# A change to a kernel

A Trainium2 kernel in Tile. Each change is traced through the code before it is run; then its result is given, and at the end why.

## The inputs

From the reference program:

~~~python
D_MODEL = 1024
BATCH = 1
SEQ = 1024
DEPTH = 1
CHUNK = 64
Q_BLOCK = 128
N_HEADS_A = 8
NOPE_DIM = 64
ROPE_DIM = 32
V_DIM_A = 64
Q_LORA = 384
KV_LORA = 256
N_HEADS_B = 8
HEAD_DIM_B = 64
WIDTH_A = N_HEADS_A * V_DIM_A
WIDTH_B = N_HEADS_B * HEAD_DIM_B
ROPE_THETA = 10000.0
EPS = 1e-6
SPLITS = (Q_LORA, KV_LORA, ROPE_DIM, WIDTH_A, WIDTH_B, WIDTH_B, WIDTH_B,
          N_HEADS_B, WIDTH_B, D_MODEL, D_MODEL)
D_IN = sum(SPLITS)
kernel_name = "hybrid_mla_fox_gated_block"
_drawn_inputs = setup_inputs
def setup_inputs(seed: int = 0) -> dict:
    key = jax.random.key(seed)
    ks = jax.random.split(key, 24)
    f32 = jnp.float32
    nrm = lambda k, shape, s: jax.random.normal(k, shape, f32) * s
    gain = lambda k, n: 1.0 + 0.05 * jax.random.normal(k, (DEPTH, n), f32)
    x = jax.random.normal(ks[0], (BATCH, SEQ, D_MODEL), f32)
    c = jax.random.normal(ks[1], (BATCH, D_MODEL), f32)
    offset = jax.random.randint(ks[2], (BATCH, 1), 0, 4096, dtype=jnp.int32)
    positions = offset + jnp.arange(SEQ, dtype=jnp.int32)[None, :]
    return {
        "x": x,
        "c": c,
        "positions": positions,
        "w_ada": nrm(ks[3], (DEPTH, D_MODEL, 3 * D_MODEL), 0.5 * D_MODEL ** -0.5),
        "b_ada": nrm(ks[4], (DEPTH, 3 * D_MODEL), 0.02),
        "norm_w": gain(ks[5], D_MODEL),
        "w_in": nrm(ks[6], (DEPTH, D_MODEL, D_IN), D_MODEL ** -0.5),
        "b_f": jax.random.uniform(ks[7], (DEPTH, N_HEADS_B), f32, 1.0, 5.0),
        "q_lora_norm_w": gain(ks[8], Q_LORA),
        "kv_lora_norm_w": gain(ks[9], KV_LORA),
        "w_uq": nrm(ks[10], (DEPTH, Q_LORA, N_HEADS_A * (NOPE_DIM + ROPE_DIM)), Q_LORA ** -0.5),
        "w_ukv": nrm(ks[11], (DEPTH, KV_LORA, N_HEADS_A * (NOPE_DIM + V_DIM_A)), KV_LORA ** -0.5),
        "qn_nope_a": gain(ks[12], NOPE_DIM),
        "qn_rope_a": gain(ks[13], ROPE_DIM),
        "kn_nope_a": gain(ks[14], NOPE_DIM),
        "kn_rope_a": gain(ks[15], ROPE_DIM),
        "qn_b": gain(ks[16], HEAD_DIM_B),
        "kn_b": gain(ks[17], HEAD_DIM_B),
        "w_branch_a": nrm(ks[18], (DEPTH, WIDTH_A, D_MODEL), WIDTH_A ** -0.5),
        "w_branch_b": nrm(ks[19], (DEPTH, WIDTH_B, D_MODEL), WIDTH_B ** -0.5),
        "w_out": nrm(ks[20], (DEPTH, D_MODEL, D_MODEL), D_MODEL ** -0.5),
    }
def setup_inputs(seed=0):
    import zlib
    import numpy as np
    out = dict(_drawn_inputs(seed))
    spreads = {}
    factors = {'b_ada': 5.072,
     'norm_w': 4.421,
     'q_lora_norm_w': 8.0,
     'kv_lora_norm_w': 8.0,
     'w_uq': 3.202,
     'qn_nope_a': 8.0,
     'qn_rope_a': 8.0,
     'kn_nope_a': 8.0,
     'kn_rope_a': 8.0,
     'qn_b': 8.0,
     'kn_b': 8.0}
    for name, (base, spread) in spreads.items():
        noise = np.random.default_rng([zlib.crc32(name.encode()), seed]).standard_normal(out[name].shape)
        drawn = base * np.exp(spread * noise) if base else spread * noise
        out[name] = __import__('jax').numpy.asarray(drawn.astype(out[name].dtype))
    for name, factor in factors.items():
        out[name] = (out[name] * factor).astype(out[name].dtype)
    return out
~~~

## The kernel

This version passes the check below. Parts that the changes do not touch are left out, as marked.

~~~python
from collections import deque
from contextlib import ExitStack
import numpy as np
import concourse.bass as bass
import concourse.bacc as bacc
import concourse.tile as tile
from concourse import mybir
from concourse.bass_utils import run_bass_kernel_spmd
F32 = mybir.dt.float32
F32R = mybir.dt.float32r
BF16 = mybir.dt.bfloat16
I32 = mybir.dt.int32
# ... lines 13 to 16 left out
P = 128
S = 1024
D = 1024
KT = 8
ST = 8
H = 8
NL = 6
# ... lines 24 to 26 left out
def _two_pi_parts(bits=7, n=5):
    rest, out = 2.0 * np.pi, []
    for _ in range(n):
# ... lines 30 to 32 left out
        out.append(float(c))
        rest -= c
    return out
class Slots:
    def __init__(self, pool, prefix, count, width):
        self.prefix, self.width, self.n = prefix, width, 0
        self.free, self.held, self.pools = deque(), {}, {}
        self.add(pool, count)
    def add(self, pool, count):
        for _ in range(count):
            tag = f"{self.prefix}{len(self.pools)}"
            self.pools[tag] = pool
            self.free.append(tag)
    def get(self, shape, dtype, name):
        if not self.free:
            raise RuntimeError(f"no slot for {name}: {[str(t.tensor.name) if hasattr(t, "tensor") else tag for t, tag in self.held.values()]}")
        tag = self.free.popleft()
        n = int(np.prod(shape[1:]))
        self.n += 1
        t = self.pools[tag].tile([P, self.width], dtype, tag=tag, name=f"{name}_{tag}_{self.n}")[0:shape[0], 0:n]
        if len(shape) == 3:
            t = t.rearrange("p (a b) -> p a b", a=shape[1])
        elif len(shape) == 4:
            t = t.rearrange("p (a b c) -> p a b c", a=shape[1], b=shape[2])
        self.held[id(t)] = (t, tag)
        return t
    def put(self, *tiles):
        for t in tiles:
            self.free.append(self.held.pop(id(t))[1])
class Net:
# ... lines 63 to 67 left out
    def rsqrt(self, ssq, n, count, tag, between=iter(())):
        nc, pool = self.nc, self.sp
        v, y, a = (pool.tile([P, 32], F32, tag=f"rs_{q}", name=f"{q}_{tag}", bufs=2)[:, 0:n] for q in "vya")
        nc.vector.tensor_scalar(out=v, in0=ssq, scalar1=1.0 / count, scalar2=EPS, op0=ALU.mult, op1=ALU.add)
        nc.vector.tensor_scalar(out=y.bitcast(I32), in0=v.bitcast(I32), scalar1=-0.5, scalar2=float(0x5F3759DF),
                                op0=ALU.mult, op1=ALU.add)
        for _ in range(3):
            next(between, None)
            nc.vector.scalar_tensor_tensor(out=a, in0=y, scalar=-0.5, in1=y, op0=ALU.mult, op1=ALU.mult)
            next(between, None)
# ... lines 78 to 80 left out
    def load_w(self, src, shape, name):
        raw = self.U.get(shape, F32, f"raw_{name}")
        self.nc.sync.dma_start(raw, src)
        return raw
    def split(self, raw, name, scale=None, engine=None):
        nc = self.nc
        engine = engine or nc.vector
        shape = list(raw.shape)
        hi = self.U.get(shape, F32R, f"hi_{name}")
        lo = self.U.get(shape, F32R, f"lo_{name}")
        step = 1 if scale is not None else (shape[1] + 1) // 2
        for a in range(0, shape[1], step):
            ks = slice(a, min(a + step, shape[1]))
            if scale is None:
                nc.scalar.copy(hi[:, ks], raw[:, ks])
                engine.tensor_tensor(out=lo[:, ks], in0=raw[:, ks], in1=hi[:, ks].bitcast(F32), op=ALU.subtract)
            else:
                nc.scalar.activation(hi[:, a], raw[:, a], AF.Copy, scale=scale[:, a:a + 1])
                nc.vector.scalar_tensor_tensor(out=lo[:, a], in0=raw[:, a], scalar=scale[:, a:a + 1],
                                               in1=hi[:, a].bitcast(F32), op0=ALU.mult, op1=ALU.subtract)
        self.U.put(raw)
        return hi, lo
# ... lines 103 to 110 left out
    def transpose(self, out, in_):
        self.pe_time += 107.0
        self.nc.tensor.transpose(out=out, in_=in_, identity=self.ident)
# ... lines 114 to 116 left out
    def fill_to(self, t):
        while self.fill is not None and self.pe_time < t and self.pe_time >= self.fill_from:
            r = next(self.fill, None)
            if r is None:
                self.fill = None
            elif r:
                self.fill_from = self.pe_time + (r if len(self.fbanks) == 1 else 0.0)
    def consts(self):
        nc, t, U = self.nc, self.t, self.U
# ... lines 126 to 139 left out
        self.lq = v[:, 32:35]
# ... lines 141 to 145 left out
        self.bf_row = v[:, 41:49]
        self.b_gate = v[:, 49:57]
        self.b1 = cp.tile([P, KT], F32, name="b1")
# ... lines 149 to 158 left out
    def rope_tables(self):
# ... lines 160 to 192 left out
        for nm, w in (("q", wqs), ("k", wk)):
            tab = Hs.get([P, 2, 256], F32, f"tab{nm}")
            self.tabs.append(tab)
# ... lines 196 to 202 left out
            tabs.append((C, Sn))
        self.tab_q, self.tab_k = tabs
        Hs.put(w1, w2, self.misc_raw)
    def phase0(self):
        nc, t, U, Hs = self.nc, self.t, self.U, self.Hs
        hi, lo = self.hT_hi, self.hT_lo
        xT = self.xT
        xs, wada, cqw = {}, {}, []
# ... lines 211 to 218 left out
        def load_cq(gi):
            cqw.append(self.load_w(t["w_cq"][:, 2 * gi:2 * gi + 2], [P, 2, 424], f"cq{gi}"))
# ... lines 221 to 230 left out
        ssq = self.sp.tile([P, ST], F32, name="xssq")
        def square(st):
            junk = Hs.get([P, 512], F32, f"junk{st}")
            nc.scalar.activation(junk.bitcast(BF16), xs[st], AF.Square, accum_out=ssq[:, st:st + 1])
            Hs.put(junk)
        def scale(pair, between=iter(())):
            a, b = pair
            r = self.rsqrt(ssq[:, a:b + 1], 2, D, f"x{a}", between)
            nc.gpsimd.tensor_scalar(out=xs[a], in0=xs[a], scalar1=r[:, 0:1], scalar2=0.0, op0=ALU.mult, op1=ALU.add)
            nc.vector.tensor_scalar(out=xs[b], in0=xs[b], scalar1=r[:, 1:2], scalar2=None, op0=ALU.mult)
        def warm(n, src):
            for _ in range(n):
                self.transpose(self.warm_bank[:, 0:P], src[:, 0:P])
        pts = {}
        def turn(st, wide):
            if wide:
                pt = self.bank("s", f"xt{st}")
                halves = [pt[:, 0:512], pt[:, 512:1024]]
# ... lines 249 to 251 left out
            for k in range(KT):
# ... lines 253 to 255 left out
        def evac(st, engines):
            cols = slice(st * P, (st + 1) * P)
            for j, e in enumerate(engines):
                src = pts[st][j].rearrange("p (k c) -> p k c", k=4)
                (nc.scalar.copy if e == "a" else nc.vector.tensor_copy)(xT[:, 4 * j:4 * j + 4, cols], src)
# ... lines 261 to 270 left out
        def ada_v(kt):
            w = wada[kt]
            for i, rc in enumerate(shares(kt)[0]):
                x, acc = w[rc // 4][:, rc % 4], parts[kt][:, 0]
                if i == 0:
                    nc.vector.tensor_scalar(out=acc, in0=x, scalar1=col(rc), scalar2=None, op0=ALU.mult)
                else:
                    nc.vector.scalar_tensor_tensor(out=acc, in0=x, scalar=col(rc), in1=acc, op0=ALU.mult, op1=ALU.add)
                yield
        def ada_s(kt):
            w = wada[kt]
            ws = lambda rc: w[rc // 4][:, rc % 4]
            v, sc, pl, _ = shares(kt)
            if v:
                parts[kt] = Hs.get([P, 2, 256], F32, f"acc{kt}")
            for rc in sc:
                nc.scalar.activation(ws(rc), ws(rc), AF.Copy, scale=col(rc))
            for rc in pl:
                nc.gpsimd.tensor_scalar(out=ws(rc), in0=ws(rc), scalar1=col(rc), scalar2=0.0, op0=ALU.mult, op1=ALU.add)
            if len(sc) == 4:
                pair = w[0][:, 2:4]
                nc.gpsimd.tensor_tensor(out=pair, in0=pair, in1=w[1][:, 0:2], op=ALU.add)
            for rc in (sc[1:2] if len(sc) == 4 else sc[1:]) + pl:
                nc.gpsimd.tensor_tensor(out=ws(sc[0]), in0=ws(sc[0]), in1=ws(rc), op=ALU.add)
        def ada_sum(kt, pas=None, rcs=None):
            w = wada[kt]
            v, sc, _, pe = shares(kt)
            if pas is None:
                pa = self.bank("t", f"pada{kt}")
                pas = pa[:, 0:64], pa[:, 64:128]
            pe = pe if rcs is None else rcs
            end = not pe or pe[-1] == shares(kt)[3][-1]
            for j in range(2):
                cs = slice(j * P, (j + 1) * P)
                ops = [(w[rc // 4][:, rc % 4, cs], col(rc).broadcast_to([P, 64])) for rc in pe]
                if v and end:
                    ops.append((parts[kt][:, 0, cs], ones))
                if sc and end:
                    ops.append((w[sc[0] // 4][:, sc[0] % 4, cs], ones))
                for i, (a, b) in enumerate(ops):
                    self.mm(pas[j], a, b, i == 0 and (rcs is None or pe[0] == shares(kt)[3][0]), end and i == len(ops) - 1)
            if not end:
                return
            nc.vector.tensor_scalar(out=gs[:, kt, 0:1], in0=pas[0][:, 0:1], scalar1=self.b_shift[:, kt:kt + 1], scalar2=None,
                                    op0=ALU.add)
            nc.vector.scalar_tensor_tensor(out=gs[:, kt, 1:2], in0=pas[1][:, 0:1], scalar=self.b1[:, kt:kt + 1],
                                           in1=self.nw[:, kt:kt + 1], op0=ALU.add, op1=ALU.mult)
            wada.pop(kt)
            if v:
                Hs.put(parts.pop(kt))
            U.put(*w)
        def modulate(kt, sts=range(NL)):
            c = slice(sts[0] * P, (sts[-1] + 1) * P)
            nc.vector.tensor_scalar(out=xT[:, kt, c], in0=xT[:, kt, c], scalar1=gs[:, kt, 1:2], scalar2=gs[:, kt, 0:1],
                                    op0=ALU.mult, op1=ALU.add)
            nc.scalar.copy(hi[:, kt, c], xT[:, kt, c])
        def low(kt, sts=range(NL)):
            c = slice(sts[0] * P, (sts[-1] + 1) * P)
            nc.vector.tensor_tensor(out=lo[:, kt, c], in0=xT[:, kt, c], in1=hi[:, kt, c].bitcast(F32), op=ALU.subtract)
        def products(kt, sts=range(NL)):
            wh, wl = self.cqw[kt // 2]
            for a, b in ((hi, wh), (hi, wl), (lo, wh)):
                for st in sts:
                    self.mm(banks[st][:, 0:424], a[:, kt, st * P:(st + 1) * P], b[:, kt % 2],
# ... lines 335 to 348 stand in the diff
        self.warm_bank = self.bank("f", "warm")
        early = range(4)
        run = lambda gen: [None for _ in gen]
        for st in early:
            square(st)
        warm(26, xs[0])
        scale((0, 1))
        turn(1, False)
        turn(0, True)
        evac(1, "aa")
        ada_s(0)
        v = ada_v(0)
        scale((2, 3), v)
        run(v)
        evac(0, "aa")
        pas = self.bank("o", "pada0_0")[:, 0:64], self.bank("f", "pada0_1")[:, 0:64]
        ada_sum(0, pas)
        turn(3, False)
        turn(2, True)
        evac(3, "dd")
        self.cqw.append(cqw[0])
        wh = U.get([P, 2, 424], F32R, "hi_cq0")
        wl = U.get([P, 2, 424], F32R, "lo_cq0")
        nc.scalar.copy(wh, cqw[0])
        square(4)
        evac(2, "aa")
        accs = [self.bank("s", f"cq_s{i}") for i in range(2)]
        modulate(0, early)
        nc.vector.tensor_tensor(out=wl, in0=cqw[0], in1=wh.bitcast(F32), op=ALU.subtract)
        U.put(cqw[0])
        self.cqw[0] = wh, wl
        low(0, early)
        square(5)
        ada_s(1)
        v = ada_v(1)
        next(v)
        scale((4, 5), v)
        run(v)
        banks = [accs[0][:, 0:512], accs[0][:, 512:1024], accs[1][:, 0:512], accs[1][:, 512:1024]]
        products(0, early)
        pas = self.bank("o", "pada1_0")[:, 0:64], self.bank("f", "pada1_1")[:, 0:64]
        ada_sum(1, pas)
        ada_s(2)
        modulate(1, early)
        low(1, early)
        turn(5, False)
# ... lines 395 to 408 stand in the diff
        load_cq(2)
        load(5)
        modulate(2)
# ... lines 412 to 417 stand in the diff
            if 5 <= kt + 3 < KT:
                ada_s(kt + 3)
            if kt + 1 < KT:
                modulate(kt + 1)
            if kt + 4 < KT:
                if kt % 2:
                    load_cq(kt // 2 + 2)
                load(kt + 4)
                if kt == 3:
                    self.kvw = [self.load_w(t["w_ckv"][:, 4 * i:4 * i + 4], [P, 4, 256], f"ckv{i}") for i in range(2)]
                    load_x(6, 7)
            if 5 <= kt + 3 < KT:
                run(ada_v(kt + 3))
            if kt + 1 < KT:
# ... lines 432 to 471 stand in the diff
            if k == n // P - 1:
                self.U.put(*self.lraw.pop((lat, g)))
            yield
    def latents(self):
        nc, t, U = self.nc, self.t, self.U
        hi, lo = self.hT_hi, self.hT_lo
        one = U.get([2 * H, S], F32, "fg_one")
        nc.gpsimd.memset(one, 1.0)
        nc.sync.dma_start(self.bq_d[:, 2:4], one)
        nc.sync.dma_start(self.bk_d[:, 0:2], one)
        U.put(one)
        self.lat = {}
        def places(q, n):
            self.lat[q] = tuple([U.get([P, S], F32R, f"{q}T{e}{k}") for k in range(n)] for e in "hl")
        self.lraw, self.lssq = {}, {}
        self.kr = self.sp.tile([P, ST, 32], F32, name="kr_raw")
        self.z = self.sp.tile([P, H, ST], F32, name="z")
        def cq(st, o):
            sl = slice(st * P, (st + 1) * P)
            for kt in range(KT):
# ... lines 492 to 500 stand in the diff
                accs[st] = self.bank(tag, f"ckv{st}")
            o = accs[st - st % 2][:, st % 2 * 256:st % 2 * 256 + 256]
            sl = slice(st * P, (st + 1) * P)
            for kt in range(KT):
# ... lines 505 to 563 stand in the diff
        next(turns["ckv", 1])
        next(turns["ckv", 1])
    def krope(self):
        nc, sp, Hs = self.nc, self.sp, self.Hs
        work = Hs.get([P, 2, 256], F32, "krw")
        a, b = (work[:, j].rearrange("p (s c) -> p s c", c=32) for j in range(2))
        nc.vector.tensor_tensor(out=a, in0=self.kr, in1=self.kr, op=ALU.mult)
        ssq = sp.tile([P, ST], F32, name="kr_ssq")
        nc.vector.reduce_sum(ssq, a, axis=AX.X)
        r = self.rsqrt(ssq, ST, 32, "kr")
        nc.vector.tensor_tensor(out=self.kr, in0=self.kr, in1=r.unsqueeze(2).broadcast_to([P, ST, 32]), op=ALU.mult)
        C, Sn = self.tab_k
        nc.vector.tensor_tensor(out=a, in0=self.kr, in1=C, op=ALU.mult)
        nc.vector.tensor_tensor(out=b[:, :, 0:16], in0=self.kr[:, :, 16:32], in1=Sn[:, :, 0:16], op=ALU.mult)
        nc.vector.tensor_tensor(out=b[:, :, 16:32], in0=self.kr[:, :, 0:16], in1=Sn[:, :, 16:32], op=ALU.mult)
        nc.vector.tensor_tensor(out=self.kr, in0=a, in1=b, op=ALU.add)
        Hs.put(work)
        Hs.put(self.tabs[1])
    def forget(self):
        nc, t, Hs = self.nc, self.t, self.Hs
        n = H * ST
        z = self.z.rearrange("p h s -> p (h s)")
        work = [Hs.get([P, 512], F32, f"fg{i}") for i in range(3)]
        az, e, u, d, l, m = (work[0][:, 64 * j:64 * j + 64] for j in range(6))
        nc.scalar.activation(az, z, AF.Abs)
        nc.scalar.activation(e, az, AF.Exp, scale=-1.0)
        nc.vector.tensor_scalar(out=u, in0=e, scalar1=1.0, scalar2=None, op0=ALU.add)
        nc.vector.tensor_scalar(out=d, in0=u, scalar1=-1.0, scalar2=None, op0=ALU.add)
        nc.scalar.activation(l, u, AF.Ln)
        yield
        nc.vector.tensor_scalar(out=m, in0=d, scalar1=0.0, scalar2=None, op0=ALU.is_equal)
        nc.vector.tensor_tensor(out=d, in0=d, in1=m, op=ALU.add)
        nc.vector.reciprocal(d, d)
        nc.vector.tensor_tensor(out=l, in0=l, in1=d, op=ALU.mult)
        nc.vector.tensor_tensor(out=l, in0=l, in1=m, op=ALU.add)
        nc.vector.tensor_tensor(out=l, in0=l, in1=e, op=ALU.mult)
        nc.vector.scalar_tensor_tensor(out=l, in0=z, scalar=0.0, in1=l, op0=ALU.min, op1=ALU.subtract)
        yield
        pt = self.bank("t", "fg_pt")
        self.transpose(pt[0:n, 0:P], l)
        lT, cs, cum, tri = (work[1][0:n, P * j:P * j + P] for j in range(4))
        ch, cl, nh, nl = (work[2][0:n, P * j:P * j + P].bitcast(F32R) for j in range(4))
        tri = tri[:, 0:n]
        nc.sync.dma_start(tri, t["tri"])
        nc.vector.tensor_copy(lT, pt[0:n, 0:P])
        nc.vector.tensor_tensor_scan(out=cs, data0=lT, data1=lT, initial=0.0, op0=ALU.add, op1=ALU.bypass)
        yield
        po = self.bank("t", "fg_po")
        self.mm(po[0:n, 0:1], tri, cs[:, P - 1:P], True, True)
        off = self.sp.tile([n, 1], F32, name="fg_off")
        nc.vector.tensor_copy(off, po[0:n, 0:1])
        nc.vector.tensor_scalar(out=cum, in0=cs, scalar1=off, scalar2=None, op0=ALU.add)
        nc.vector.tensor_copy(ch, cum)
        nc.vector.tensor_tensor(out=cl, in0=cum, in1=ch.bitcast(F32), op=ALU.subtract)
        nc.vector.tensor_scalar(out=nh, in0=ch.bitcast(F32), scalar1=-1.0, scalar2=None, op0=ALU.mult)
        nc.vector.tensor_scalar(out=nl, in0=cl.bitcast(F32), scalar1=-1.0, scalar2=None, op0=ALU.mult)
        yield
        bq, bk = self.bq_d, self.bk_d
        for r, src in ((0, ch), (1, cl)):
            nc.sync.dma_start(bq[:, r].rearrange("h (s c) -> h s c", c=P), src.bitcast(F32))
        for r, src in ((2, nh), (3, nl)):
            nc.sync.dma_start(bk[:, r].rearrange("h (s c) -> h s c", c=P), src.bitcast(F32))
        Hs.put(*work)
        yield
    def g2q(self, sp):
        nc, U = self.nc, self.U
        cqh, cql = self.lat["cq"]
        ssq = self.sp.tile([P, 48], F32, tag="qssq", bufs=1, name=f"qssq{sp}")
        s2 = self.sp.tile([P, 32], F32, tag="qss2", bufs=1, name=f"qss2{sp}")
        raws = []
        for e in range(2):
# ... lines 635 to 637 left out
            for i in range(3):
                for k in range(3):
                    self.mm3(q[:, i * 256:(i + 1) * 256], cqh[k][:, sl], cql[k][:, sl],
                             self.uq[i][0][:, k], self.uq[i][1][:, k], k == 0, k == 2)
            raw = U.get([P, 768], F32, f"qraw{st}")
            raws.append(raw)
            nc.scalar.copy(raw, q[:, 0:768])
            nc.scalar.activation(q[:, 0:768], raw, AF.Square)
            nc.vector.reduce_sum(ssq[:, 24 * e:24 * e + 24], q[:, 0:768].rearrange("p (h d) -> p h d", d=32), axis=AX.X)
            if e == 0:
                self.fill_to(self.pe_time + 3000)
        s3 = ssq.rearrange("p (e h) -> p e h", e=2)
# ... lines 650 to 656 left out
        for e in range(2):
            st, raw, r = 2 * sp + e, raws[e], r2[:, 16 * e:16 * e + 16]
            qa = raw.rearrange("p (h d) -> p h d", d=96)
# ... lines 660 to 673 left out
            items.append((self.qa_d[st], qa, (U, raw)))
        self.store(*items)
    def store(self, *items):
        for dst, src, slot in self.pending:
            self.nc.sync.dma_start(dst, src)
            slot[0].put(slot[1])
        self.pending = items
    def g2k(self, sp):
        nc, U = self.nc, self.U
        ckh, ckl = self.lat["ckv"]
        ssq = self.sp.tile([P, 16], F32, tag="kssq", bufs=1, name=f"kssq{sp}")
        raws, items = [], []
        for e in range(2):
# ... lines 687 to 693 left out
            raw = self.Hs.get([P, H, 64], F32, f"kraw{st}")
            raws.append(raw)
            nc.scalar.copy(raw, kv[:, 0:512].rearrange("p (h d) -> p h d", d=64))
            v3 = kv[:, 512:1024].rearrange("p (h d) -> p h d", d=64)
            vhl = U.get([P, H, P], F32R, f"vhl{st}")
            nc.scalar.copy(vhl[:, :, 0:64], v3)
            nc.vector.tensor_tensor(out=vhl[:, :, 64:128], in0=v3, in1=vhl[:, :, 0:64].bitcast(F32), op=ALU.subtract)
            sq = kv[:, 0:512].rearrange("p (h d) -> p h d", d=64)
            nc.scalar.activation(sq, raw, AF.Square)
            nc.vector.reduce_sum(ssq[:, 8 * e:8 * e + 8], sq, axis=AX.X)
            items.append((self.va_d[st], vhl.bitcast(F32), (U, vhl)))
            if e == 0:
                self.fill_to(self.pe_time + 2500)
        r2 = self.rsqrt(ssq, 16, 64, f"g2k_{sp}")
        for e in range(2):
            st, raw, r = 2 * sp + e, raws[e], r2[:, 8 * e:8 * e + 8]
            ka = U.get([P, H, 96], F32, f"ka{st}")
            nc.vector.tensor_tensor(out=ka[:, :, 0:64], in0=raw, in1=r.unsqueeze(2).broadcast_to([P, H, 64]), op=ALU.mult)
            nc.gpsimd.tensor_scalar(out=ka[:, :, 64:96], in0=self.kr[:, st].unsqueeze(1).broadcast_to([P, H, 32]),
                                    scalar1=1.0, scalar2=0.0, op0=ALU.mult, op1=ALU.add)
            self.Hs.put(raw)
            items.append((self.ka_d[st], ka, (U, ka)))
        self.store(*items)
    def g1b(self, hook):
        nc, t, U, Hs = self.nc, self.t, self.U, self.Hs
# ... lines 719 to 723 left out
        yield False
        w[0] = [self.split(x, f"b0_{e}") for e, x in enumerate(w[0])]
        yield False
        self.rows = []
        for ci in range(6):
            kind, half = ci // 2, ci % 2
            for sp in range(4):
                if sp == 0:
                    load(ci + 1)
                if sp in (1, 2) and ci < 5:
                    w[ci + 1][sp - 1] = self.split(w[ci + 1][sp - 1], f"b{ci + 1}_{sp - 1}")
                u = 4 * ci + sp - 9
                for x in self.rows:
                    next(x, None)
                if 0 <= u < 15 and u % 2 == 0:
                    self.rows.append(self.gate_row(u // 2))
                    next(self.rows[-1])
# ... lines 741 to 743 left out
                for i in range(2):
                    st = 2 * sp + i
                    sl = slice(st * P, (st + 1) * P)
                    for kt in range(KT):
                        wh, wl = w[ci][kt // 4]
                        for e, (a, b) in enumerate(((self.hT_hi, wh), (self.hT_hi, wl), (self.hT_lo, wh))):
                            self.mm(acc[:, i * 256:(i + 1) * 256], a[:, kt, sl], b[:, kt % 4],
                                    kt == 0 and e == 0, kt == KT - 1 and e == 2)
                            if e == 2 and kt % 2 and (i, kt) != (1, KT - 1):
                                yield False
                a3 = acc.rearrange("p (g d) -> p g d", d=64)
                if kind == 2:
                    vhl = U.get([P, 8, P], F32R, f"bv{ci}_{sp}")
                    nc.scalar.copy(vhl[:, :, 0:64], a3)
# ... lines 758 to 760 left out
                else:
                    o = Hs.get([P, 8, 64], F32, f"bo{ci}_{sp}")
                    sq = Hs.get([P, 8, 64], F32, f"bsq{ci}_{sp}")
                    nc.scalar.copy(o, a3)
                    nc.scalar.activation(sq, o, AF.Square)
                    if sp == 0:
                        ssq = self.sp.tile([P, 32], F32, tag="bssq", bufs=2, name=f"bssq{ci}")
                        outs = []
                    nc.vector.reduce_sum(ssq[:, 8 * sp:8 * sp + 8], sq, axis=AX.X)
                    Hs.put(sq)
                    self.store_b()
                    outs.append(o)
                    if sp == 3:
                        r = self.rsqrt(ssq, 32, 64, f"b{ci}_{sp}")
                        dst = (self.qb_d, self.kb_d)[kind]
                        items = []
                        for j, o in enumerate(outs):
                            nc.vector.tensor_tensor(out=o, in0=o, op=ALU.mult,
                                                    in1=r[:, 8 * j:8 * j + 8].unsqueeze(2).broadcast_to([P, 8, 64]))
                            items.append((dst[2 * j:2 * j + 2, :, half * 256:half * 256 + 256].rearrange("s p c -> p s c"),
# ... lines 781 to 788 left out
                yield 1000.0
    def store_b(self, *items):
        for dst, src, slot in self.pending_b:
            self.nc.sync.dma_start(dst, src)
            slot[0].put(slot[1])
        self.pending_b = items
    def gate_row(self, ch):
# ... lines 796 to 798 left out
        yield
        yield
        for rc in range(8):
            nc.scalar.activation(w[:, rc], w[:, rc], AF.Copy, scale=self.c_col[:, rc:rc + 1])
            if rc:
                nc.gpsimd.tensor_tensor(out=w[:, 0], in0=w[:, 0], in1=w[:, rc], op=ALU.add)
        yield
        yield
# ... lines 807 to 814 left out
        yield
# ... lines 816 to 819 left out
        yield
# ... lines 821 to 825 left out
    def fillers(self):
        nc, t, U, Hs = self.nc, self.t, self.U, self.Hs
# ... lines 828 to 830 left out
        def load(k):
            if k < len(chunks):
                kind, c = chunks[k]
                src = t["w_t"][c] if kind == "t" else t["w_br"][kind, c]
                w[k] = self.load_w(src, [P, KT, P], f"f{k}")
# ... lines 836 to 845 left out
        def first():
            if 0 in w:
                w[0] = self.split(w[0], "f0")
# ... lines 849 to 851 left out
        yield from self.g1b(first)
        for pos, (k, u) in enumerate(todo):
            kind, c, e, sh = u
            for x in self.rows:
                next(x, None)
            start = pos == 0 or todo[pos - 1][0] != k
            last = pos + 1 == len(todo) or todo[pos + 1][0] != k
            if kind == 0 and start and c == 0:
                while len(self.y) < 4:
                    yield 1000.0
# ... lines 862 to 865 left out
            if (last if kind == "t" else (e, sh) == (0, 1)) and k + 1 < len(chunks):
                w[k + 1] = self.split(w[k + 1], f"f{k + 1}")
# ... lines 868 to 870 left out
            if kind == "t":
                ops = [(a[:, kt], b[:, kt, sl]) for kt in range(KT)
# ... lines 873 to 878 left out
            for i, (a, b) in enumerate(ops):
                self.mm(acc, a, b, i == 0, i == len(ops) - 1)
                if i < len(ops) - 1:
                    yield False
            if kind == "t":
                th = Hs.get([P, 512], F32, f"th{k}{sh}")
                nc.scalar.activation(th, acc, AF.Tanh, scale=0.5)
# ... lines 886 to 893 left out
            else:
# ... lines 895 to 899 left out
                else:
# ... lines 901 to 903 left out
                    nc.scalar.copy(self.hT_hi[:, c, sl], mf)
                    low.append((c, sh))
# ... lines 906 to 923 left out
            yield 1300. if kind == "t" and c < 8 else 1000.
    def w_out_load(self, c):
        self.wo[c] = [self.load_w(self.t["w_out"][c, k], [P, 2, 512], f"wo{c}{k}") for k in range(4)]
    def w_out_split(self, c, k):
        self.wo[c][k] = self.split(self.wo[c][k], f"wo{c}{k}", engine=self.nc.gpsimd)
    def load_y(self, br, k):
        self.y[4 * br + k] = self.load_w((self.ya_d if br == 0 else self.yb_d)[k], [P, S], f"y{br}{k}")
    def split_y(self, br, k):
        self.y[4 * br + k] = self.split(self.y[4 * br + k], f"y{br}{k}")
    def prep_a(self, n):
        nc, U = self.nc, self.U
# ... lines 935 to 937 left out
        for nm, dram, vec in spec:
            src = U.get([P, ST, P], F32, f"{nm}s{n}")
            nc.sync.dma_start(src[:, :, 0:96], dram[:, :, h].rearrange("s p d -> p s d"))
            srcs.append(src)
        yield
        ops = []
        for (nm, dram, vec), src in zip(spec, srcs):
            hi, lo = U.get([P, S], F32R, f"{nm}1_{n}"), U.get([P, S], F32R, f"{nm}2_{n}")
            ops += [hi, lo]
            for g in range(2):
                pt = self.bank("t", f"{nm}t{n}{g}")
                for i in range(4):
                    self.transpose(pt[0:96, i * P:(i + 1) * P], src[:, g * 4 + i, 0:96])
                x = (slice(0, 96), slice(g * 512, (g + 1) * 512))
                nc.scalar.activation(hi[x], pt[0:96], AF.Copy, scale=vec[0:96])
                nc.vector.scalar_tensor_tensor(out=lo[x], in0=pt[0:96], scalar=vec[0:96], in1=hi[x].bitcast(F32),
                                               op0=ALU.mult, op1=ALU.subtract)
                if g == 1:
                    U.put(src)
# ... lines 957 to 960 left out
                yield
    def prep_b(self, n):
        nc, U = self.nc, self.U
# ... lines 964 to 966 left out
        def load(nm, dram):
            src = U.get([P, ST, P], F32, f"{nm}s{n}")
            nc.sync.dma_start(src, dram[:, :, cols].rearrange("s p d -> p s d"))
            return src
# ... lines 971 to 975 left out
        def group(nm, src, vec, g):
            pt = self.bank("t", f"{nm}t{n}{g}")
            for i in range(4):
                self.transpose(pt[:, i * P:(i + 1) * P], src[:, g * 4 + i])
            sl = slice(g * 512, (g + 1) * 512)
            own = (slice(0, 64), slice(64, 128))
            for e in range(2):
                nc.scalar.activation(x1[nm, e][own[e], sl], pt[own[e]], AF.Copy, scale=vec[own[e]])
            for e in range(2):
                hi = x1[nm, e][own[e], sl].bitcast(F32)
                lo, again = (x2[nm, e][0:64, sl], x1[nm, e][own[1 - e], sl])[::1 if nm == "q" else -1]
                nc.vector.scalar_tensor_tensor(out=lo, in0=pt[own[e]], scalar=vec[own[e]], in1=hi,
                                               op0=ALU.mult, op1=ALU.subtract)
                nc.gpsimd.tensor_scalar(out=again, in0=hi, scalar1=1.0, scalar2=0.0, op0=ALU.mult, op1=ALU.add)
            if g == 1:
                U.put(src)
        src = load("q", self.qb_d)
        yield
        operands("q", self.bq_d)
        group("q", src, self.vqb, 0)
        yield
        group("q", src, self.vqb, 1)
        yield
        src = load("k", self.kb_d)
        yield
        operands("k", self.bk_d)
        group("k", src, self.vkb, 0)
# ... lines 1003 to 1006 left out
        yield
        group("k", src, self.vkb, 1)
        yield
# ... lines 1010 to 1013 left out
    def scores(self, n, i):
# ... lines 1015 to 1023 left out
        for pi, (qq, kk) in enumerate(passes):
# ... lines 1025 to 1038 left out
        def finish():
            sm = pa.tile([P, 1], F32, tag="sm", bufs=4, name=f"sm{n}_{i}")
            nc.scalar.activation(p[:, 0:w], sv, AF.Exp, bias=nm, accum_out=sm)
            yield
# ... lines 1043 to 1045 left out
            yield
        return finish()
    def turn(self, n, g, j):
# ... lines 1049 to 1051 left out
        pt = self.bank("t", f"pt{n}_{g}{j}")
        for i in range(i0, 4):
            self.transpose(pt[:, i * P:(i + 1) * P], self.p[n, 4 * g + i][:, j * P:(j + 1) * P])
# ... lines 1055 to 1058 left out
        nc.scalar.copy(ph[:, c0:], pt[:, c0:])
        nc.vector.tensor_tensor(out=pl[:, c0:], in0=pt[:, c0:], in1=ph[:, c0:].bitcast(F32), op=ALU.subtract)
        def product():
# ... lines 1062 to 1075 left out
            nc.scalar.copy(tmp[0:64], o[64:128])
# ... lines 1077 to 1083 left out
            if n % 2 == 1:
# ... lines 1085 to 1093 left out
                else:
                    nc.vector.tensor_tensor(out=op, in0=op, in1=gate[:, sl], op=ALU.mult)
                    self.y[7] = hi, lo = self.U.get([P, S], F32R, "yhi7"), self.U.get([P, S], F32R, "ylo7")
                    for e in range(2):
                        sl = slice(512 * e, 512 * e + 512)
                        op = self.opair[:, sl]
                        nc.scalar.copy(hi[:, sl], op)
# ... lines 1101 to 1103 left out
    def attention(self):
# ... lines 1105 to 1114 left out
        next(preps[0])
        self.fill_to(self.pe_time + 6000)
        next(preps[1])
        self.load_v(0)
        self.fill_to(self.pe_time + 1000)
        for _ in range(4):
            self.fill_to(self.pe_time + 1500)
            next(preps[0])
        for c, i in enumerate((0, 4, 1, 5, 2, 3, 6)):
            if c == 3:
                self.load_v(1)
            if c == 4:
                while not self.g1b_done:
                    next(self.fill)
                self.fbanks = "fg"
            if finish:
                next(finish)
            f = self.scores(0, i)
            if finish:
                next(finish)
            finish = f
            if c < 4:
                next(preps[1])
# ... lines 1138 to 1140 left out
        for n in range(N):
            for k in range(12):
# ... lines 1143 to 1145 left out
                if (n, k) in parts:
                    next(preps[parts[n, k]])
                last, finish = finish, None
                if last:
                    next(last)
                if k in ahead and n + ahead[k][0] < N:
                    finish = self.scores(n + ahead[k][0], ahead[k][1])
                if last:
                    next(last)
# ... lines 1155 to 1164 left out
                queue.append(pr)
        queue.pop(0)()
    def output(self):
        nc, t, Hs, U = self.nc, self.t, self.Hs, self.U
# ... lines 1169 to 1177 left out
        for u in range(2 * ST):
# ... lines 1179 to 1185 left out
            for k in range(KT):
                wh, wl = self.wo[c][k // 2]
                self.mm3(acc, self.hT_hi[:, k, sl], self.hT_lo[:, k, sl], wh[:, k % 2], wl[:, k % 2], k == 0, k == KT - 1)
# ... lines 1189 to 1193 left out
    def build(self):
# ... lines 1195 to 1212 left out
        self.hT_hi = hp.tile([P, KT, S], F32R, name="hT_hi")
        self.hT_lo = hp.tile([P, KT, S], F32R, name="hT_lo")
        self.U = Slots(hp, "u", 23, 1024)
        self.Hs = Slots(hp, "h", 11, 512)
        self.fill = None
# ... lines 1218 to 1227 left out
        with tc.manual_schedule():
            with tc.tile_pool(name="ps2a", bufs=1, space=PSUM) as self.ps2:
                self.consts()
                with tc.tile_pool(name="xp", bufs=1) as xp:
                    self.xT = xp.tile([P, KT, NL * P], F32, name="xT")
# ... lines 1233 to 1236 left out
                next(fg)
                self.krope()
                next(fg)
                for sp in range(4):
                    self.g2q(sp)
                    if sp < 3:
                        self.fill_to(self.pe_time + 8000)
                        next(fg)
                for hi, lo in self.uq + list(zip(*self.lat["cq"])):
# ... lines 1246 to 1250 left out
                self.uk = [self.split(w, f"ukv{i}", scale=self.lkv) for i, w in enumerate(uk)]
                self.fill_to(self.pe_time + 6000)
                next(fg, None)
# ... lines 1254 to 1257 left out
                for hi, lo in self.uk + list(zip(*self.lat["ckv"])):
# ... lines 1259 to 1263 left out
            for _ in self.fill or ():
# ... lines 1265 to 1333 left out
~~~

## The check

Each version is built for the chip and then run in the instruction-level simulator with its race detector on. The run must end, and the outputs must be finite and agree with the reference within bounds. A version can fail by a data race, a semaphore race, a deadlock, NaN or inf, wrong values, a read of memory that it has not written, or a refusal by the build. The simulator fills memory that was never written with NaN and refuses most reads of bytes that still belong to an earlier tile. Tile gives a tile its slot at its first write; tiles of one tag take their slots in the order in which the code first writes them, while other ready work may be reordered; a deadlock over slots is found when the kernel is built. The race detector takes semaphore waits and drains, with what follows from them, as order. Queue order serves between TensorE's matmuls and transposes, except in the row-tile case below; on another engine it does not order a compute instruction's write after an earlier compute instruction's read, whatever the distance. It also counts as data races, when nothing orders them, two engines on one PSUM bank and 32-partition quadrant, reads included; two matmuls from different row tiles of one tiling mode into one bank and quadrant; and two Pool instructions in which different Q7 cores both read or both write the same 16 partitions, the cores being counted from each operand's start partition. A wait on an engine's compute instruction covers its earlier compute instructions. Most reads of SBUF or PSUM bytes last written under another tensor's name are refused, padding included.

## Change 1, to the kernel above

~~~diff
--- before.py
+++ after.py
@@ -335,14 +335,17 @@
                             kt == 0 and b is wh and a is hi, kt == KT - 1 and a is lo)
         def late(st, wide):
             turn(st, wide)
+            yield
             m = U.get([P, KT, P], F32, f"xm{st}")
             for k in range(KT):
                 nc.vector.tensor_scalar(out=m[:, k], in0=pts[st][k // 4][:, k % 4 * P:(k % 4 + 1) * P],
                                         scalar1=gs[:, k, 1:2], scalar2=gs[:, k, 0:1], op0=ALU.mult, op1=ALU.add)
+            yield
             cols = slice(st * P, (st + 1) * P)
             nc.scalar.copy(hi[:, :, cols], m)
             nc.vector.tensor_tensor(out=lo[:, :, cols], in0=m, in1=hi[:, :, cols].bitcast(F32), op=ALU.subtract)
             U.put(m)
+            yield
         self.cqw = []
         self.gs = gs = self.sp.tile([P, KT, 2], F32, name="gs")
         ones = self.ones.broadcast_to([P, 64])
@@ -395,14 +398,15 @@
         run(ada_v(2))
         products(1, early)
         evac(5, "aa")
+        self.cqw.append(self.split(cqw[1], "cq1"))
         ada_sum(2)
         turn(4, False)
-        self.cqw.append(self.split(cqw[1], "cq1"))
         ada_s(3)
         evac(4, "aa")
         banks += [self.bank("o", "cq_o"), self.bank("f", "cq_f")]
         for kt in range(2):
             modulate(kt, (4, 5))
+        for kt in range(2):
             low(kt, (4, 5))
             products(kt, (4, 5))
         load(4)
@@ -412,6 +416,7 @@
         run(ada_v(3))
         ada_s(4)
         low(2)
+        products(2, early)
         ada_sum(3)
         run(ada_v(4))
         for kt in range(2, KT):
@@ -432,40 +437,40 @@
                 low(kt + 1)
             if kt % 2 == 0 and kt + 2 < KT:
                 self.cqw.append(self.split(cqw[kt // 2 + 1], f"cq{kt // 2 + 1}"))
-            products(kt)
-            if kt + 2 < KT:
+            if kt == 5:
+                square(6)
+                square(7)
+            if kt == 6:
+                scale((6, 7))
+                self.kvs = [self.split(w, f"ckv{i}") for i, w in enumerate(self.kvw)]
+            products(kt, (4, 5) if kt == 2 else range(NL))
+            if 4 <= kt + 2 < KT:
                 ada_sum(kt + 2)
-        self.kvs = [self.split(w, f"ckv{i}") for i, w in enumerate(self.kvw)]
-        self.cq_banks = banks
-        self.late, self.square, self.scale = late, square, scale
-    def lat_raw(self, n, st, count, lat):
-        g, per = st // 4, 1024 // n
+        self.cq_banks, self.late = banks, late
+    def lat_raw(self, lat, st, count=1):
+        g, per = st // 4, 2 if lat == "cq" else 4
         if (lat, g) not in self.lssq:
             self.lssq[lat, g] = self.sp.tile([P, 4], F32, tag=f"{lat}ssq", bufs=2, name=f"{lat}ssq{g}")
-            self.lraw[lat, g] = [self.U.get([P, per, n], F32, f"{lat}raw{g}{i}") for i in range(4 // per)]
+            self.lraw[lat, g] = [self.U.get([P, per, 848 // per], F32, f"{lat}raw{g}{i}") for i in range(4 // per)] \
+                if lat == "cq" else [self.U.get([P, 4, 256], F32, f"{lat}raw{g}")]
         x = st % 4
         return self.lraw[lat, g][x // per][:, x % per:x % per + count]
-    def lat_evac(self, src, n, st, count, lat):
-        nc = self.nc
-        raw = self.lat_raw(n, st, count, lat)
-        ssq = self.lssq[lat, st // 4]
-        nc.scalar.copy(raw, src.rearrange("p (s n) -> p s n", s=count))
-        for i in range(count):
-            nc.scalar.activation(src[:, i * n:(i + 1) * n], raw[:, i], AF.Square,
-                                 accum_out=ssq[:, st % 4 + i:st % 4 + i + 1])
-    def lat_scale(self, n, g, lat):
+    def lat_scale(self, n, g, lat, engines="pppp"):
         nc = self.nc
         r = self.rsqrt(self.lssq[lat, g], 4, n, f"{lat}{g}")
-        for i in range(4):
-            raw = self.lat_raw(n, 4 * g + i, 1, lat)[:, 0]
-            nc.gpsimd.tensor_scalar(out=raw, in0=raw, scalar1=r[:, i:i + 1], scalar2=0.0, op0=ALU.mult, op1=ALU.add)
+        for i, e in enumerate(engines):
+            raw = self.lat_raw(lat, 4 * g + i)[:, 0, 0:n]
+            if e == "p":
+                nc.gpsimd.tensor_scalar(out=raw, in0=raw, scalar1=r[:, i:i + 1], scalar2=0.0, op0=ALU.mult, op1=ALU.add)
+            else:
+                nc.scalar.activation(raw, raw, AF.Copy, scale=r[:, i:i + 1])
     def lat_turn(self, n, g, lat):
         nc = self.nc
         hi, lo = self.lat[lat]
         for k in range(n // P):
             pt = self.bank("t", f"lt{lat}{g}{k}")
             for i in range(4):
-                self.transpose(pt[:, i * P:(i + 1) * P], self.lat_raw(n, 4 * g + i, 1, lat)[:, 0, k * P:(k + 1) * P])
+                self.transpose(pt[:, i * P:(i + 1) * P], self.lat_raw(lat, 4 * g + i)[:, 0, k * P:(k + 1) * P])
             sl = slice(g * 512, (g + 1) * 512)
             nc.scalar.copy(hi[k][:, sl], pt)
             nc.vector.tensor_tensor(out=lo[k][:, sl], in0=pt, in1=hi[k][:, sl].bitcast(F32), op=ALU.subtract)
@@ -492,9 +497,13 @@
                 wh, wl = self.cqw[kt // 2]
                 self.mm3(o[:, 0:424], hi[:, kt, sl], lo[:, kt, sl], wh[:, kt % 2], wl[:, kt % 2], kt == 0, kt == KT - 1)
         def ev(st, o):
-            nc.scalar.copy(self.kr[:, st], o[:, 384:416])
-            nc.vector.tensor_tensor(out=self.z[:, :, st], in0=o[:, 416:424], in1=self.bf_row, op=ALU.add)
-            self.lat_evac(o[:, 0:384], 384, st, 1, "cq")
+            raw = self.lat_raw("cq", st)[:, 0]
+            nc.scalar.copy(raw, o[:, 0:424])
+            nc.scalar.activation(o[:, 0:384], raw[:, 0:384], AF.Square,
+                                 accum_out=self.lssq["cq", st // 4][:, st % 4:st % 4 + 1])
+            nc.gpsimd.tensor_scalar(out=self.kr[:, st], in0=raw[:, 384:416], scalar1=1.0, scalar2=0.0,
+                                    op0=ALU.mult, op1=ALU.add)
+            nc.gpsimd.tensor_tensor(out=self.z[:, :, st], in0=raw[:, 416:424], in1=self.bf_row, op=ALU.add)
         accs = {}
         def ckv(st, tag="t"):
             if st % 2 == 0:
@@ -505,59 +514,65 @@
                 wh, wl = self.kvs[kt // 4]
                 self.mm3(o, hi[:, kt, sl], lo[:, kt, sl], wh[:, kt % 4], wl[:, kt % 4], kt == 0, kt == KT - 1)
         def kev(st):
-            self.lat_evac(accs[st][:, 0:512], 256, st, 2, "ckv")
+            raw, o = self.lat_raw("ckv", st, 2), accs[st].rearrange("p (s c) -> p s c", s=2)
+            nc.scalar.copy(raw, o)
+            for i in range(2):
+                x = st % 4 + i
+                nc.scalar.activation(o[:, i], raw[:, i], AF.Square, accum_out=self.lssq["ckv", st // 4][:, x:x + 1])
         ev(0, self.cq_banks[0])
         ev(1, self.cq_banks[1])
-        self.square(6)
-        self.square(7)
-        self.scale((6, 7))
         ckv(0)
         ckv(1)
-        self.late(6, True)
+        late = self.late(6, True), self.late(7, True)
+        next(late[0])
         ev(2, self.cq_banks[2])
         ev(3, self.cq_banks[3])
+        self.lat_scale(384, 0, "cq")
+        next(late[0])
         ckv(2)
-        self.lat_scale(384, 0, "cq")
-        self.late(7, True)
-        ckv(3)
+        next(late[1])
         ev(4, self.cq_banks[4])
         ev(5, self.cq_banks[5])
+        next(late[0])
+        next(late[1])
+        kev(0)
+        next(late[1])
         places("cq", 3)
         turns = {(q, g): self.lat_turn(n, g, q) for q, n in (("cq", 384), ("ckv", 256)) for g in range(2)}
-        kev(0)
-        ckv(4, "o")
+        ckv(3)
         next(turns["cq", 0])
-        ckv(5)
         kev(2)
-        next(turns["cq", 0])
         cq6 = self.bank("f", "cq6")
         cq(6, cq6)
         next(turns["cq", 0])
+        ev(6, cq6)
         cq7 = self.bank("s", "cq7")
         cq(7, cq7)
-        kev(4)
-        ev(6, cq6)
+        next(turns["cq", 0])
+        ev(7, cq7)
+        self.lat_scale(384, 1, "cq", "papa")
         for pair in self.cqw:
             U.put(*pair)
         self.fill = self.fillers()
         next(self.fill)
         uq = [self.load_w(t["w_uq"][:, :, i * 256:(i + 1) * 256], [P, 3, 256], f"uq{i}") for i in range(3)]
         places("ckv", 2)
-        ev(7, cq7[:, 0:512])
+        self.lat_scale(256, 0, "ckv")
+        ckv(4, "o")
+        ckv(5)
+        next(turns["ckv", 0])
+        kev(4)
+        next(self.fill)
+        next(turns["cq", 1])
         ckv(6, "o")
-        self.lat_scale(256, 0, "ckv")
+        next(turns["cq", 1])
         next(turns["ckv", 0])
+        self.uq = [self.split(w, f"uq{i}", scale=self.lq) for i, w in enumerate(uq)]
         ckv(7)
-        next(turns["ckv", 0])
-        self.lat_scale(384, 1, "cq")
+        next(turns["cq", 1])
         kev(6)
         for pair in self.kvs:
             U.put(*pair)
-        next(self.fill)
-        next(turns["cq", 1])
-        self.uq = [self.split(w, f"uq{i}", scale=self.lq) for i, w in enumerate(uq)]
-        next(turns["cq", 1])
-        next(turns["cq", 1])
         self.lat_scale(256, 1, "ckv")
         self.rope_tables()
         self.fill_to(self.pe_time + 9000)
~~~

### Trace

1. Hunks in order.
 - `late` becomes a generator with three yields: turn, `m`, then `hi`/`lo`.
 - The split of `cqw[1]` moves ahead of `ada_sum(2)`; both `modulate(kt, (4, 5))` precede the lows; `products(2, early)` is hoisted.
 - Loop: `square(6)`, `square(7)` at kt 5; `scale((6, 7))` and the `kvs` split at kt 6; kt 2 multiplies only tiles 4 and 5.
 - `lat_raw` for cq becomes [P, 2, 424]; `lat_evac` goes. `lat_scale` gains ACT.
 - `ev` copies 424 columns, and Pool reads `kr` and `z` from the raw.
 - `kev` is inlined.
 - The latents sequence is reordered: PSUM tags s, t, o, f and U slots.

2. Is any product lost or doubled? For kt 2, `products(2, early)` covers tiles 0-3 and the loop's `(4, 5)` covers the rest; kt 3 to 7 use `range(NL)`. The start flag needs kt 0 and the stop flag kt 7, so no bank restarts midway. `products(2, early)` reads `self.cqw[1]`, appended before `ada_sum(2)`, and `hi`/`lo` column 2, written by `modulate(2)` and `low(2)` above it. Each element receives each term once. The guard `4 <= kt + 2` is always true from kt 2, so `ada_sum(4)` to `ada_sum(7)` remain.

3. Are `kvw` and xs 6, 7 present when now used? The kt 3 trip has `self.kvw = ...` and `load_x(6, 7)`. Squares come at kt 5, scale and split at kt 6. Both later. At kt 6 U holds cqw 8, kvw 2, xs at most 2: 12, rising at most to 15, then 14. Within 23.

4. Generator counts. `late[0]` is advanced after `ckv(1)`, after `lat_scale(384, 0)`, and after `ev(5)`: three. `late[1]` is advanced after `ckv(2)`, after `late[0]`'s third, and after `kev(0)`: three. Each third `next` stops at the final yield, so all bodies run and no StopIteration arises. `cq(6)` and `cq(7)` follow both third steps, so `hi`/`lo` for tiles 6 and 7 are written before being read. Turns: cq 0 gets three, cq 1 three, ckv 0 two, ckv 1 two at the end, matching 384/128 and 256/128.

5. PSUM tag s. `accs` hold tiles 0-1 and 2-3. `late(6, True)` takes an s bank after `ev(0)` and `ev(1)`; `late(7, True)` takes the next after `ev(2)` and `ev(3)`. `cq7` takes pt6's place after `late[0]` has read it. No later tile is needed by the reader it waits for, so no cycle.

6. Tag t. ckv0 (tiles 0, 1) and ckv2 (2, 3) use two banks. The first cq turn follows `kev(0)`; the second follows `kev(2)`, itself after `ckv(3)`. Could `ckv(3)`'s start flag harm tile 2 in the same bank? The Trainium skill's PSUM page states that a first matmul clears bits, not data; tile 2's group is already complete, and tile 3 writes other columns. Closed. On o, ckv4 comes after `ev(4)` and ckv6 after `kev(4)`. On f, cq6 comes after `ev(5)`, and `fillers` compute only after `ev(6)`.

7. New raw layout. `848 // 2` is 424; 2 × 424 = 848 of a 1024-wide slot. ckv is 4 × 256 = 1024. `nc.scalar.copy(raw, o[:, 0:424])` writes all that is read: 0:384 for the square, 384:416 for `kr`, 416:424 for `z`. `lat_scale` cuts `[:, 0, 0:n]`, and the transposes slice k·128 up to 384, so the tail columns are not scaled. Values are the same as before.

8. Legality. `z` and `kr` are now made by Pool from `raw` and `bf_row`, all SBUF; the GPSIMD rule against PSUM is respected. All these operands span 128 partitions from 0, so each Q7 core keeps to its own 16. `kev`'s ACT writes fp32 squares into PSUM, as ScalarE may. `nc.scalar.activation(raw, raw, AF.Copy, scale=r[...])` takes a [P, 1] scale. Tile tracks the ACT and Pool accesses of these tiles.

9. `lssq` is created inside `lat_raw`, called first in both `ev` and `kev`. `self.lssq["cq", 0]` is full after `ev(3)`, before `lat_scale(384, 0)`; group 1 after `ev(7)`; ckv 0 after `kev(2)`; ckv 1 after `kev(6)`. No partial statistics are read.

10. U slots in latents. After `late[1]` ends: cqw 8, kvs 4, cq raws 4, ckv raw 1 = 17; `places("cq", 3)` makes 23. Turns of cq 0 give 2 back, cqw 8: 13. The first `next(self.fill)` loads two b0 halves if the omitted loader matches `w[ci][kt // 4]`: 15. uq 3: 18. `places("ckv", 2)`: 22. `kev(4)` opens ckv group 1: 23.

11. The second `next(self.fill)` then splits b0 while `kvs` is still held; formerly `kvs` had been put. A split needs two slots before its `put(raw)`: 25, then 26 at the second half, settling at 25. Turn ckv 0 gives 1 back: 24. The uq split goes to 26-25, 27-26, 28-27. Peak 28.

12. Does this overflow? `Slots(hp, "u", 23, 1024)` alone would raise "no slot". But `Slots.add` exists, and `xp` holds `xT` of 8 × 768 × 4 = 24576 bytes, six slots' worth, dead after `phase0`. With six added, 29 covers 28. Where the addition stands is in the omitted lines 1233-1236. Printed lines show that `xT` is not touched in latents, so nothing printed prevents it, yet nothing confirms it.

13. Early slot use: the split of cqw[1] before `ada_sum(2)` holds two slots longer. Visible holders there are wada 2 and 3 (4), cqw0 2, cq1 raw and its pair 3, plus remaining xs, far under 23.

14. Weighing: data flow, PSUM reuse and statistics close. The riskiest new access is the uq split with `kvs` still held, closed only if the dead `xT` space joins U before latents. A pass is the likelier forecast; the alternative is a build error for lack of a slot.

Verdict before the run: it passes the check (chance of passing: 69 in 100).

### Result

The version passed the check.

## Why change 1 passed

A near version read memory that it had not written, or went out of bounds:

~~~text
RuntimeError: Attempt to read data for sbuf tensor gs_142 (id: 36) accessed memory that's uninitialized
~~~

From that version to this one (the hunks that bear on the fault; 5 others are left out):

~~~diff
--- before.py
+++ after.py
@@ -414,4 +417,6 @@
         ada_s(4)
         low(2)
+        products(2, early)
+        ada_sum(3)
         run(ada_v(4))
         for kt in range(2, KT):
@@ -439,34 +444,25 @@
                 scale((6, 7))
                 self.kvs = [self.split(w, f"ckv{i}") for i, w in enumerate(self.kvw)]
-            if kt == 2:
-                products(kt, range(4))
-                ada_sum(3)
-                products(kt, (4, 5))
-            else:
-                products(kt)
-            if kt + 2 < KT:
+            products(kt, (4, 5) if kt == 2 else range(NL))
+            if 4 <= kt + 2 < KT:
                 ada_sum(kt + 2)
         self.cq_banks, self.late = banks, late
-    def lat_raw(self, n, st, count, lat):
-        g, per = st // 4, 1024 // n
+    def lat_raw(self, lat, st, count=1):
+        g, per = st // 4, 2 if lat == "cq" else 4
         if (lat, g) not in self.lssq:
             self.lssq[lat, g] = self.sp.tile([P, 4], F32, tag=f"{lat}ssq", bufs=2, name=f"{lat}ssq{g}")
-            self.lraw[lat, g] = [self.U.get([P, per, n], F32, f"{lat}raw{g}{i}") for i in range(4 // per)]
+            self.lraw[lat, g] = [self.U.get([P, per, 848 // per], F32, f"{lat}raw{g}{i}") for i in range(4 // per)] \
+                if lat == "cq" else [self.U.get([P, 4, 256], F32, f"{lat}raw{g}")]
         x = st % 4
         return self.lraw[lat, g][x // per][:, x % per:x % per + count]
-    def lat_evac(self, src, n, st, count, lat):
-        nc = self.nc
-        raw = self.lat_raw(n, st, count, lat)
-        ssq = self.lssq[lat, st // 4]
-        nc.scalar.copy(raw, src.rearrange("p (s n) -> p s n", s=count))
-        for i in range(count):
-            nc.scalar.activation(src[:, i * n:(i + 1) * n], raw[:, i], AF.Square,
-                                 accum_out=ssq[:, st % 4 + i:st % 4 + i + 1])
-    def lat_scale(self, n, g, lat):
+    def lat_scale(self, n, g, lat, engines="pppp"):
         nc = self.nc
         r = self.rsqrt(self.lssq[lat, g], 4, n, f"{lat}{g}")
-        for i in range(4):
-            raw = self.lat_raw(n, 4 * g + i, 1, lat)[:, 0]
-            nc.gpsimd.tensor_scalar(out=raw, in0=raw, scalar1=r[:, i:i + 1], scalar2=0.0, op0=ALU.mult, op1=ALU.add)
+        for i, e in enumerate(engines):
+            raw = self.lat_raw(lat, 4 * g + i)[:, 0, 0:n]
+            if e == "p":
+                nc.gpsimd.tensor_scalar(out=raw, in0=raw, scalar1=r[:, i:i + 1], scalar2=0.0, op0=ALU.mult, op1=ALU.add)
+            else:
+                nc.scalar.activation(raw, raw, AF.Copy, scale=r[:, i:i + 1])
     def lat_turn(self, n, g, lat):
         nc = self.nc
~~~

The easiest break is the order of `gs` for row 3. In the first loop trip, kt 2, `modulate(kt + 1)` is `modulate(3)` and reads `gs[:, 3, 1:2]` and `gs[:, 3, 0:1]`. The only writer of these columns is `ada_sum(3)`, through `gs[:, kt, 0:1]` and `gs[:, kt, 1:2]`. Here `ada_sum(3)` stands before the loop, after `run(ada_v(3))`, so the columns are written first. The trips then stay one ahead: at kt 2 `ada_sum(4)` serves `modulate(4)` of kt 3, up to `ada_sum(7)` at kt 5 for `modulate(7)` of kt 6.

The near version had no `ada_sum(3)` before the loop. It put it between `products(kt, range(4))` and `products(kt, (4, 5))` inside trip kt 2, below `modulate(3)` in the same trip. Its message names `gs_142` as uninitialized; it gives no instruction, but `modulate(3)` is the only printed read of row 3 coded above that `ada_sum(3)`.

The rule comes from Tile's tracing and the check: Tile orders a read after writes already traced, so a write coded later cannot serve it. Moving `products(2, early)` out with `ada_sum(3)` keeps the matmuls beside it and restores the order. The near version's effect on a chip: not run.

The trace in hindsight. The forecast was right, but no step tested the risk that the near version shows. Step 2 recounts `products` and lists "`ada_sum(4)` to `ada_sum(7)`", yet never sets `ada_sum(3)` against `modulate(3)` of trip kt 2.

Step 13 is false at "holds two slots longer": `split` gets `hi` and `lo` and ends with `self.U.put(raw)`, so the lasting extra is one; two is only transient.

Step 12 rested on a guess that slots are added in omitted lines. The peak of 28 in steps 10 and 11 recounts correctly, with the `g1b` loader assumed. The pass settles that enough slots existed, not where they were added. Steps 5 and 6 took the numbers of s and t banks from unprinted lines.

To carry over. When a software-pipelined loop's first trip is partly hoisted, check for each per-row value, such as a column of `gs`, that its writer is coded before the reader that runs one row ahead.
